# A change to a kernel

A Trainium2 kernel in raw Bass. Each change is traced through the code before it is run; then its result is given, and at the end why.

## The inputs

From the reference program:

~~~python
D_MODEL = 1024
BATCH = 1
SEQ = 1024
DEPTH = 1
RET_HEADS = 4
RET_HEAD_DIM = D_MODEL // 2 // RET_HEADS
RET_WIDTH = RET_HEADS * RET_HEAD_DIM
RET_CHUNK = 128
DN_HEADS = 4
DN_HEAD_DIM = D_MODEL // 2 // DN_HEADS
DN_WIDTH = DN_HEADS * DN_HEAD_DIM
DN_CHUNK = 64
CONV_WIDTH = 4
ROPE_THETA = 10000.0
N_GROUPS = 4
EXPERTS_PER_GROUP = 8
N_EXPERTS = N_GROUPS * EXPERTS_PER_GROUP
TOP_K = 2
D_EXPERT = D_MODEL // 2
N_MOD = 6
NORM_EPS = 1e-6
IN_COLS = 4 * RET_WIDTH + 4 * DN_WIDTH + 2 * DN_HEADS
GRID_W = 64
NA_HEAD_DIM = 64
NA_WIDTH = D_MODEL // 2
NA_HEADS = NA_WIDTH // NA_HEAD_DIM
NA_KH = 8
NA_KW = 16
GLA_HEADS = 4
GLA_VAL_WIDTH = D_MODEL - NA_WIDTH
GLA_DV = GLA_VAL_WIDTH // GLA_HEADS
GLA_DK = GLA_DV // 2
GLA_KEY_WIDTH = GLA_HEADS * GLA_DK
GLA_GATE_RANK = 16
GLA_GATE_NORM = 16.0
GLA_CHUNK = 64
D_MIX = NA_WIDTH + GLA_VAL_WIDTH
D_FF = 4 * D_MODEL
D_IN = sum(IN_SPLITS)
EPS = 1e-6
_drawn_inputs = setup_inputs
def setup_inputs(seed=0):
    out = dict(first_inputs(seed))
    for name, value in second_inputs(seed + 1).items():
        if name != "x":
            out[name + "_2"] = value
    return out
def setup_inputs(seed=0):
    import zlib
    import numpy as np
    out = dict(_drawn_inputs(seed))
    spreads = {}
    factors = {'dn_norm_w': 3.976,
     'norm2_w': 2.831,
     'b_group': 3.707,
     'b_expert': 5.624,
     'final_norm_w': 4.217,
     'ln_mix_g_2': 3.141,
     'na_rpb_2': 143.125,
     'gla_gate_bias_fwd_2': 4.309,
     'gla_gate_bias_bwd_2': 4.503,
     'gla_norm_g_2': 20.675,
     'ln_ff_g_2': 10.845,
     'ln_final_g_2': 21.625}
    for name, (base, spread) in spreads.items():
        noise = np.random.default_rng([zlib.crc32(name.encode()), seed]).standard_normal(out[name].shape)
        drawn = base * np.exp(spread * noise) if base else spread * noise
        out[name] = __import__('jax').numpy.asarray(drawn.astype(out[name].dtype))
    for name, factor in factors.items():
        out[name] = (out[name] * factor).astype(out[name].dtype)
    return out
~~~

## The kernel

This version passes the check below. Parts that the changes do not touch are left out, as marked.

~~~python
import itertools
import math
from collections import namedtuple
from contextlib import ExitStack
import numpy as np
import concourse.bass as bass
from concourse import mybir
F32 = mybir.dt.float32
I32 = mybir.dt.int32
U32 = mybir.dt.uint32
ALU = mybir.AluOpType
ACT = mybir.ActivationFunctionType
# ... lines 13 to 15 left out
T = 1024
# ... lines 17 to 26 left out
GROUPS, PER_GROUP = 4, 8
NE = GROUPS * PER_GROUP
DE = D // 2
FULLS = 2 * T // (P // 2 + 1)
BLOCKS = FULLS + NE // 2
# ... lines 32 to 43 left out
EARLY_AT, TABLES_AT, A_AT, N_AT, U_AT = 3584, 11136, 11904, 11904 + 32 * KB, 11904 + 64 * KB
def shape_constants():
# ... lines 46 to 51 left out
    c["ones"] = np.ones((P, P))
# ... lines 53 to 61 left out
    c["window"] = np.where((k >= start) & (k < start + KW), 0.0, NEG)
# ... lines 63 to 65 left out
    c["ret_mask"] = np.concatenate([np.where(i[None, :] >= j, g ** -(j + 1.0), 0.0) * DH ** -0.5 for g in gamma], 1)
# ... lines 67 to 78 left out
        m.inc = (sem, step)
# ... lines 80 to 83 left out
    def up(self):
        self.made += 1
        return Mark(self.sem, self.made * self.step, self.step)
    def now(self):
        return Mark(self.sem, self.made * self.step, self.step)
    def __call__(self, n):
        return Mark(self.sem, (self.base + n) * self.step, self.step)
class Program:
# ... lines 92 to 94 left out
        self.V, self.A, self.G = self.flag("vector_order"), self.flag("scalar_order"), self.flag("gpsimd_order")
        self.barrier = Signal(nc.alloc_semaphore("barrier"), "barrier")
    def flag(self, name, step=1, new=False):
        if name not in self.signals:
            was = None if new else next((x for x in self.spare[step] if x.name == name), None) or (self.spare[step][0] if self.spare[step] else None)
            if was is None:
                self.count += 1
                self.signals[name] = Signal(self.nc.alloc_semaphore(f"{name}_{self.count}"), name, step, alone=new)
# ... lines 103 to 106 left out
    def on(self, names, loads="", gathers="", way=""):
        names, loads, gathers = names.split(), loads.split(), gathers.split()
        made = [self.flag(n + way) for n in names] + [self.flag(n + way, 16) for n in loads] + [self.flag(n + way, 16, new=True) for n in gathers]
        return namedtuple("Signals", names + loads + gathers)(*made)
    def retire(self, signals):
        for signal in signals:
            self.signals.pop(signal.name)
            if not signal.alone:
                self.spare[signal.step].append(signal)
# ... lines 116 to 164 left out
def transposes(k, bank, src, n=4):
# ... lines 166 to 173 left out
Front = namedtuple("Front", "x xn scrap ss acc ring cT pos posf ang cnt red cos sin w qkvg mod gate1")
RING = 3
# ... lines 176 to 184 left out
def front(k, b, hT, affine, affine_rows, cols, gate2, ret_s, wz):
    s = k.on("acc_zero c_silu ada_step columns_made columns_out affine_ready squared eps_added rstd xn_ready turned_0 turned_1 half_0_out half_1_out projected "
# ... lines 187 to 195 left out
    k.retire(s)
# ... lines 197 to 243 left out
def front_ada_vector(k, s, b, q):
    v, j = k.nc.vector, q // NK
    n, loads = (q, 1) if q < NK else ((q - NK) % RING, (q - NK) // RING + 2)
    v.wait_ge(*(s.wa_0, s.wa_1, s.wa_2, s.wa_3, s.wa_4, s.wa_5, s.wa_6, s.wa_7)[n](loads))
# ... lines 248 to 253 left out
def front_vector(k, s, b, hT, affine, affine_rows, cols, gate2):
    v, V = k.nc.vector, k.V
# ... lines 256 to 260 left out
    v.wait_ge(*s.columns_made(1))
    v.tensor_copy(b.mod[:, 0:2 * NK], k.bank[0][:, 0:2 * NK]).then_inc(*s.columns_out.up().inc)
    v.wait_ge(*s.columns_out(1))
# ... lines 264 to 306 left out
def front_turned_scalar(k, s, hT, affine, i):
    a = k.nc.scalar
    a.wait_ge(*s.turned_0(i + 1))
    for f in range(4):
        src = k.bank[4 + 2 * (i % 2)][:, f * P:(f + 1) * P]
        a.activation(hT[:, f, i * P:(i + 1) * P], src, ACT.Identity, scale=affine[:, 0, f:f + 1], bias=affine[:, 1, f:f + 1]).then_inc(*s.half_0_out.up().inc)
def front_squares_scalar(k, s, b, i):
# ... lines 314 to 317 left out
    a.activation(b.scrap[:, :], b.x[:, i, :], ACT.Square, scale=D ** -0.5, accum_out=b.ss[:, i:i + 1]).then_inc(*s.squared.up().inc)
def front_rows_scalar(k, s, b, i):
# ... lines 320 to 323 left out
    a.activation(b.xn[i % 2][:, :], b.x[:, i, :], ACT.Copy, scale=b.ss[:, i:i + 1]).then_inc(*s.xn_ready.up().inc)
# ... lines 325 to 352 left out
def front_turn(k, s, b, i):
# ... lines 354 to 358 left out
    transposes(k, k.bank[4 + 2 * (i % 2)], b.xn[i % 2][:, 0:BANK]).then_inc(*s.turned_0.up().inc)
    transposes(k, k.bank[5 + 2 * (i % 2)], b.xn[i % 2][:, BANK:]).then_inc(*s.turned_1.up().inc)
def front_columns(k, b, bank, parts):
    for n, j in enumerate(parts):
        for f in range(NK):
            at = j * D + f * P
            t = k.nc.tensor.matmul(bank[:, n * NK + f:n * NK + f + 1], b.acc[:, at:at + P], k.c("ones")[:, 0:1], start=True, stop=True)
    return t
def front_tensor(k, s, b, hT):
# ... lines 368 to 371 left out
    front_columns(k, b, k.bank[0], (0, 1)).then_inc(*s.columns_made.up().inc)
    pe.wait_ge(*s.columns_out(1))
# ... lines 374 to 389 left out
def front_rest(k, s, b, n):
    pe = k.nc.tensor
    if n == 0:
        pe.wait_ge(*s.ada_step(3 * NK))
        front_columns(k, b, k.bank[4], (3, 4))
        for j in range(2 * NK):
            at = (3 + j // NK) * D + j % NK
            t = pe.matmul(k.bank[4][:, 2 * NK + j:2 * NK + j + 1], b.acc[:, at:at + D - j % NK:NK], k.c("ones")[:, 0:1], start=True, stop=True)
# ... lines 398 to 400 left out
    for at, bank in (((2 * D, 5), (2 * D + BANK, 6), (5 * D, 7)), ((5 * D + BANK, 4),))[n]:
        pe.matmul(k.bank[bank][:, :], k.c("ones"), b.acc[:, at:at + BANK], start=True, stop=True).then_inc(*s.rest_made.up().inc)
def rotary_vector(k, s, b):
    v, V = k.nc.vector, k.V
# ... lines 405 to 435 left out
def retention_signals(k):
    return k.on(RET, "wz_loaded", way="_ret")
# ... lines 438 to 440 left out
def retention(k, s, f, hT, retT, z, wz, zero, rpb_rows, conv_s, conv_b):
# ... lines 442 to 451 left out
    k.retire(s)
# ... lines 453 to 497 left out
    v, V = k.nc.vector, k.V
    gamma = [1.0 - 2.0 ** (-5.0 - h) for h in range(RH)]
    bank = k.bank[3 * n:3 * n + 3]
# ... lines 501 to 566 left out
def retention_scalar(k, s, b, f, retT, n):
    a = k.nc.scalar
    bank = k.bank[3 * n:3 * n + 3]
    for i in range(n, NT, 2):
# ... lines 571 to 578 left out
        a.activation(b.kw[n][:, :], b.o[n][:, :], ACT.Square, scale=DH ** -0.5).then_inc(*s.o_squared.up().inc)
# ... lines 580 to 587 left out
    bank = k.bank[3 * n:3 * n + 3]
# ... lines 589 to 651 left out
def delta_conv_signals(k):
    return k.on(CONV_SIGNALS, "w_0 w_1 w_ab_loaded taps_loaded a_log_loaded dt_loaded dn_norm_loaded bias_got bias_stored rpb_spread y_cleared", way="_conv")
# ... lines 654 to 666 left out
def delta_conv(k, s, b, hT, dtok, z, d, rpb_rows, bias_rows, zero, y_rows, ahead):
# ... lines 668 to 686 left out
    k.retire(s)
# ... lines 688 to 707 left out
def delta_conv_tensor(k, s, b, hT, d, ahead):
    pe = k.nc.tensor
    for n in range(12):
        channels_tensor(k, s, b.wbuf, hT, n, [s.raw_ready(2 * (n - 1))] if n >= 2 else [s.ab_taken(2)] if n else [],
                        {0: lambda: delta_gates_turn(k, s, b), LAST_CHANNELS: lambda: delta_conv_turn(k, s, b, LAST_CHANNELS - 1, ahead)}.get(n))
        if n == 1:
            pe.wait_ge(*s.g_ready(1))
            glf = d.gl[:, :, :].rearrange("p m h -> p (m h)")
            for j, table in enumerate(("until", "ones")):
# ... lines 717 to 747 left out
def delta_conv_scalar(k, s, b, dtok, d):
# ... lines 749 to 761 left out
    a.activation(u, u, ACT.Exp, scale=-1.0).then_inc(*A.up().inc)
# ... lines 763 to 791 left out
    v, V = k.nc.vector, k.V
# ... lines 793 to 881 left out
def delta_begin(k, hT, dtok, z, d, deltaT):
# ... lines 883 to 886 left out
    one, s = k.on("zeroed state_ready"), k.on(DELTA_SIGNALS, way="_0")
# ... lines 888 to 890 left out
def delta(k, dtok, z, d, deltaT, res_s, res_b, ahead):
    one, tiles, state = ahead.one, ahead.tiles, ahead.state
    s = [ahead.s] + [k.on(DELTA_SIGNALS, way=f"_{n}") for n in range(1, STREAMS)]
# ... lines 894 to 900 left out
    k.retire(one + sum(s, ()))
# ... lines 902 to 909 left out
    v, V = k.nc.vector, k.V
    bank = delta_banks(k, n)
# ... lines 912 to 975 left out
def delta_scalar(k, s, b, deltaT, n):
    a = k.nc.scalar
    bank = delta_banks(k, n)
    Y, vn, o, sq = b.eg, b.qT, b.B, b.at
    yield from pause(n * DELTA_LAG - AHEAD if n else 0)
    for c in range(NT // STREAMS):
# ... lines 982 to 1007 left out
        a.activation(sq, bank[0][:, :], ACT.Square, scale=DH ** -0.5).then_inc(*s.o_squared.up().inc)
# ... lines 1009 to 1048 left out
def delta_tensor(k, one, s, b, dtok, state, n):
    pe = k.nc.tensor
    bank = delta_banks(k, n)
    BM, U, X, Y, R, vn, o = (b.dec, b.kb), b.gb, b.qT, b.eg, b.kT, b.qT, b.B
    yield from pause(n * DELTA_LAG - AHEAD if n else 0)
    for c in range(NT // STREAMS):
# ... lines 1055 to 1060 left out
        pe.matmul(bank[0][:, :], k.c("ones"), b.gb, start=True, stop=True).then_inc(*s.g_summed.up().inc)
# ... lines 1062 to 1128 left out
Residual = namedtuple("Residual", "w x xn tmp ss gate1")
# ... lines 1130 to 1134 left out
def residual_signals(k):
    return k.on("out_made rows_gated x_added squared eps_added rstd xn_ready turned_0 turned_1 half_0_out half_1_out",
                "w_got_0 w_got_1 x_got_0 x_got_1 x_got_2 x_got_3 x_stored xn_stored_0 xn_stored_1", way="_res")
# ... lines 1138 to 1143 left out
def residual(k, s, b, retT, deltaT, hT, affine, x_out, xn_out, route_s, route_w):
    residual_sync(k, s, b, x_out, xn_out, route_s, route_w)
# ... lines 1146 to 1150 left out
    k.retire(s)
def residual_sync(k, s, b, x_out, xn_out, route_s, route_w):
# ... lines 1153 to 1156 left out
    route_load(k, route_s, route_w)
    for m in range(NT):
# ... lines 1159 to 1161 left out
        sy.dma_start(xn_out[m * P:(m + 1) * P, :], b.xn[m % 2][:, :]).then_inc(*(s.xn_stored_0, s.xn_stored_1)[m % 2].up().inc)
# ... lines 1163 to 1180 left out
def residual_turn(k, s, b, m):
# ... lines 1182 to 1185 left out
    transposes(k, k.bank[at], b.xn[m % 2][:, 0:BANK]).then_inc(*s.turned_0.up().inc)
    if m >= 2:
        pe.wait_ge(*s.half_1_out(4 * (m - 1)))
    transposes(k, k.bank[at + 1], b.xn[m % 2][:, BANK:]).then_inc(*s.turned_1.up().inc)
# ... lines 1190 to 1216 left out
def residual_scalar(k, s, b, hT, affine):
    a = k.nc.scalar
    for m in range(NT + 1):
        if m < NT:
            x, xn, ss = b.x[m][:, :], b.xn[m % 2][:, :], b.ss[:, m:m + 1]
# ... lines 1222 to 1225 left out
            a.activation(xn, x, ACT.Square, scale=D ** -0.5, accum_out=ss).then_inc(*s.squared.up().inc)
            a.wait_ge(*s.squared(m + 1))
            a.wait_ge(*s.rstd(m + 1))
            a.activation(xn, x, ACT.Copy, scale=ss).then_inc(*s.xn_ready.up().inc)
        if m:
            a.wait_ge(*s.turned_0(m))
            for f in range(4):
                src = k.bank[4 + 2 * ((m - 1) % 2)][:, f * P:(f + 1) * P]
                a.activation(hT[:, f, (m - 1) * P:m * P], src, ACT.Identity, scale=affine[:, 2, f:f + 1], bias=affine[:, 3, f:f + 1]).then_inc(*s.half_0_out.up().inc)
Route = namedtuple("Route", "wr br lg eq gp top ix ixf sel hot both a1 a2 a3 earlier cnt low left upto0 upto1 first lines whole blk ef place w2 row_of blk_of parts hp0 hp1 hb0 hb1 pos lT fresh")
# ... lines 1236 to 1242 stand in the diff
    sy.dma_start(b.w[:, :, 0:GROUPS], io["w_group"].rearrange("(k p) c -> p k c", p=P)).then_inc(*s.w_group_loaded.up().inc)
    sy.dma_start(b.w[:, :, GROUPS:], io["w_expert"].rearrange("(k p) c -> p k c", p=P)).then_inc(*s.w_expert_loaded.up().inc)
    sy.dma_start(b.b[:, 0:GROUPS], spread(io["b_group"], GROUPS)).then_inc(*s.b_group_loaded.up().inc)
    sy.dma_start(b.b[:, GROUPS:], spread(io["b_expert"], NE)).then_inc(*s.b_expert_loaded.up().inc)
def route(k, loads, weights, h2T, gates, where, tokens, experts):
    early, late = packed(k, "route", N_AT), packed(k, "route", N_AT + 144 * KB)
    b = Route(weights.w, weights.b, early("logits", NT, NL), early("eq", NT, NE), early("gp", NT, 8), early("top", NT, 8), early("ix", NT, 8, dt=U32),
              early("ixf", NT, 8), early("sel", NT, PER_GROUP), late("hot", 2, NT, NE), early("both", NT, NE), late("a1", NT), late("a2", NT), late("a3", NT),
              early("earlier", NT + 1, NE), early("cnt", NE, NT), early("low", NE), early("left", NE), early("upto0", 2, NE + 16), early("upto1", 2, NE + 16),
# ... lines 1252 to 1264 stand in the diff
        at += -at % 32
        made = k.at(f"{stage}_{name}", at, P, *shape, dt=dt)
        at += 4 * math.prod(shape)
        return made
    return area
def route_tensor(k, s, loads, b, h2T):
    pe = k.nc.tensor
    pe.wait_ge(*loads.w_group_loaded(1))
    pe.wait_ge(*loads.w_expert_loaded(1))
    thin_projection(k, b.wr, h2T, NL, 4).then_inc(*s.columns_made.up().inc)
    for m in range(NT):
        side = thin_side(m // 4, NL)
        pe.wait_ge(*s.columns_out(m // 4 + 1))
        t = pe.transpose(k.bank[6 * (m // 4)][:, m * NL:(m + 1) * NL], b.lT[side, m * P:(m + 1) * P], k.c("ident")[side, side])
    t.then_inc(*s.logits_made.up().inc)
    pe.wait_ge(*s.chosen_ready(1))
    flat = lambda ap: ap.rearrange("p m e -> p (m e)")
# ... lines 1282 to 1289 stand in the diff
            t = pe.matmul(k.bank[3][:, 0:BLOCKS], (b.hp0, b.hp1)[j][:, :], (b.hb0, b.hb1)[j][:, :], start=n + j == 0, stop=n + j == NT)
            t.then_inc(*s.places_read.up().inc)
def route_scalar(k, s, b):
    a = k.nc.scalar
    for h in range(2):
        side = thin_side(h, NL)
        a.wait_ge(*s.columns_made(1))
        a.activation(b.lT[side, h * BANK:(h + 1) * BANK], k.bank[4 + h][side, :], ACT.Copy).then_inc(*s.columns_out.up().inc)
    a.wait_ge(*s.group_shifted(1))
# ... lines 1299 to 1305 stand in the diff
    v.wait_ge(*V.now())
    picked = b.both[:, :, :].rearrange("p m (g e) -> p m g e", g=GROUPS)
    v.tensor_tensor(picked, lg[:, :, GROUPS:].rearrange("p m (g e) -> p m g e", g=GROUPS), wide(b.eq[:, :, 0:GROUPS], 3, PER_GROUP), ALU.mult).then_inc(*V.up().inc)
    v.wait_ge(*V.now())
    v.tensor_reduce(b.sel[:, :, :], picked.rearrange("p m g e -> p m e g"), AX.X, ALU.add).then_inc(*V.up().inc)
# ... lines 1311 to 1322 left out
    v.tensor_tensor(a2, top[:, :, 1:2].squeeze(2), top[:, :, 0:1].squeeze(2), ALU.subtract).then_inc(*s.ratio_ready.up().inc)
    v.wait_ge(*s.ratio_exp(1))
    v.scalar_tensor_tensor(a3, a2, 1.0, a1, ALU.add, ALU.mult).then_inc(*V.up().inc)
    v.wait_ge(*V.now())
    v.reciprocal(gates[:, :, 0:1].squeeze(2), a3).then_inc(*V.up().inc)
    v.wait_ge(*V.now())
    v.tensor_tensor(gates[:, :, 1:2].squeeze(2), gates[:, :, 0:1].squeeze(2), a2, ALU.mult).then_inc(*V.up().inc)
    for j in range(2):
        v.tensor_tensor(b.hot[:, j], wide(k.c("row")[:, 0:NE], 1, NT), ixf[:, :, j:j + 1].broadcast_to([P, NT, NE]), ALU.is_equal).then_inc(*V.up().inc)
    v.wait_ge(*V.now())
    v.tensor_tensor(b.both[:, :, :], b.hot[:, 0], b.hot[:, 1], ALU.add).then_inc(*V.up().inc)
    v.memset(b.earlier[:, 0, :], 0.0).then_inc(*V.up().inc)
    for n in range(NT):
# ... lines 1336 to 1342 stand in the diff
            at = 2 * n + j
            if at >= 2:
                v.wait_ge(*s.places_read(at - 1))
            v.tensor_scalar((b.hp0, b.hp1)[j][:, :], k.c("row"), b.row_of[:, n, j:j + 1], None, ALU.is_equal).then_inc(*V.up().inc)
            v.tensor_scalar((b.hb0, b.hb1)[j][:, :], k.c("row")[:, 0:BLOCKS], b.blk_of[:, n, j:j + 1], k.c("token")[:, n:n + 1],
                            ALU.is_equal, ALU.mult).then_inc(*s.places_ready.up().inc)
# ... lines 1349 to 1355 stand in the diff
    v.wait_ge(*s.logits_made(1))
    v.wait_ge(*loads.b_group_loaded(1))
    v.wait_ge(*loads.b_expert_loaded(1))
    for h in range(2):
        src = k.bank[6 * h][:, 4 * h * NL:4 * (h + 1) * NL].rearrange("p (m e) -> p m e", e=NL)
# ... lines 1361 to 1368 left out
    for n in range(NT):
        v.max_index(ix[:, n, :], top[:, n, :], gp[:, n, :]).then_inc(*V.up().inc)
    v.wait_ge(*V.now())
    v.tensor_copy(ixf[:, :, 0:1], ix[:, :, 0:1]).then_inc(*V.up().inc)
    v.tensor_tensor(gp[:, :, 0:GROUPS], gp[:, :, 0:GROUPS], top[:, :, 0:1].broadcast_to([P, NT, GROUPS]), ALU.subtract).then_inc(*s.group_shifted.up().inc)
# ... lines 1374 to 1380 stand in the diff
    v.tensor_scalar(b.low[:, :], rows, -float(P // 2), None, ALU.add).then_inc(*V.up().inc)
    v.memset(b.upto0[:, :, 0:16], 0.0).then_inc(*V.up().inc)
    v.memset(b.upto1[:, :, 0:16], 0.0).then_inc(*V.up().inc)
    v.wait_ge(*V.now())
    v.tensor_tensor(b.cnt[:, :, :], b.low[:, :].unsqueeze(2).broadcast_to([P, NE, NT]), wide(k.c("steps"), 1, NE), ALU.is_gt).then_inc(*V.up().inc)
# ... lines 1386 to 1394 left out
    v.tensor_copy(b.first[:, :, :], b.upto0[:, :, 16:]).then_inc(*V.up().inc)
    for n, d in enumerate((1, 2, 4, 8, 16)):
        src, dst = ((b.upto0, b.upto1), (b.upto1, b.upto0))[n % 2]
        v.wait_ge(*V.now())
        v.tensor_tensor(dst[:, :, 16:], src[:, :, 16:], src[:, :, 16 - d:16 - d + NE], ALU.add).then_inc(*V.up().inc)
# ... lines 1400 to 1405 stand in the diff
    v.wait_ge(*V.now())
# ... lines 1407 to 1415 stand in the diff
    v.tensor_tensor(b.fresh[:, :], b.ef[:, 1:SAME], b.ef[:, 0:SAME - 1], ALU.is_gt).then_inc(*V.up().inc)
    v.wait_ge(*V.now())
    v.scalar_tensor_tensor(b.fresh[:, :], b.ef[:, 1:SAME], float(NE), b.fresh[:, :], ALU.is_lt, ALU.mult).then_inc(*V.up().inc)
# ... lines 1419 to 1425 stand in the diff
    return known
def route_places_vector(k, s, b, where):
    v, V = k.nc.vector, k.V
    ranks = k.bank[1][:, 0:NT * NE].rearrange("p (m e) -> p m e", m=NT)
    in_full, in_half, place = b.lines[:, 0, :], b.lines[:, 1, :], b.place[:, :, :]
    v.tensor_scalar(in_half, b.first[:, 1, :], float(P // 2), float(FULLS * P), ALU.mult, ALU.add).then_inc(*V.up().inc)
# ... lines 1432 to 1448 left out
    v.tensor_copy(where[:, :, :], b.pos[:, :, :]).then_inc(*V.up().inc)
    v.wait_ge(*V.now())
    v.tensor_scalar(b.parts[:, 0], where[:, :, :], P - 1, None, ALU.bitwise_and).then_inc(*V.up().inc)
    v.tensor_scalar(b.parts[:, 1], where[:, :, :], 7, None, ALU.logical_shift_right).then_inc(*V.up().inc)
# ... lines 1453 to 1457 left out
ROWS_AHEAD = 6
SETS = 3
KNOWN = FULLS + NE + 3
SAME = 15
def experts_units():
    order = [(0, False), (1, False)]
    for g in range(NE // 2):
        order += [(FULLS + g, True), (g + 2, False)]
    order += [(g, False) for g in range(NE // 2 + 2, FULLS)]
# ... lines 1467 to 1471 left out
UNITS = experts_units()
UNIT_OF_LOAD = [u for u, (_, loads, _) in enumerate(UNITS) for _ in loads]
def experts_pass(k, scale, shift, tokens, experts, known, xn, ys, indices, begin_next):
    n_at = lambda kb: N_AT + kb * KB
    sets = [[k.at(f"e_w{j}_{n}", n_at(48 * n + 16 * j), P, NK, DE) for j in range(2)] + [k.at(f"e_w2_{n}", n_at(48 * n + 32), P, DE // P, D)] for n in range(SETS)]
    b = Experts(*([w[j] for w in sets] for j in range(3)), [k.at(f"e_rows{n}", A_AT + 4 * n * KB, P, D) for n in range(ROWS_AHEAD)],
                k.at("e_idx", n_at(158), P, BLOCKS + 1, 8, dt=U32),
                [k.at(f"e_xsT{n}", n_at(144 + 4 * n), P, NK, P) for n in range(2)], k.at("e_act", n_at(152), P, DE), k.at("e_hid", n_at(154), P, DE),
                k.at("e_hidT", n_at(156), P, DE), [k.at(f"e_y{n}", A_AT + (24 + 4 * n) * KB, P, D) for n in range(2)])
    s = k.on("idx_ready up_made half_0_turned hid_turned half_1_turned down_made silu_ready hidT_out half_0_out y_out_a hid_ready half_1_out y_out_v",
# ... lines 1482 to 1491 stand in the diff
    begin_next()
    k.meet()
    for signal, step in ((s.half_0_turned, 1), (s.half_1_turned, 1), (s.half_0_out, 4), (s.half_1_out, 4)):
        signal.made = signal.base + step * (BLOCKS + 1)
    return s
def used_blocks(engine, experts):
    at = FULLS + NE
    return [engine.value_load(experts[0:1, at + n:at + n + 1], min_val=0, max_val=(NE, NE, 2 * NE)[n]) for n in range(3)]
def group_used(used, at):
    column, _, pair = UNITS[min(at, BLOCKS - 1)]
    return used[2] > (2 * (column - FULLS) if pair else max(2 * (column - 2), 0))
def unit_used(used, unit):
    column, _, pair = unit
    return used[1] > 2 * (column - FULLS) if pair else used[0] > column
def experts_loaded(s):
    return (s.up_loaded_0, s.up_loaded_1, s.up_loaded_2), (s.gate_loaded_0, s.gate_loaded_1, s.gate_loaded_2), (s.down_loaded_0, s.down_loaded_1, s.down_loaded_2)
def experts_sync(k, s, b, experts, known):
    sy = k.nc.sync
    sy.wait_ge(*known)
    used = used_blocks(sy, experts)
    experts_load_group(k, s, b, experts, used, 0)
# ... lines 1513 to 1515 left out
def experts_load_group(k, s, b, experts, used, at):
# ... lines 1517 to 1519 left out
    with sy.If(group_used(used, at)):
        for u in range(at, min(at + 2, BLOCKS)):
            experts_load(k, s, b, experts, used, u)
        experts_load_group(k, s, b, experts, used, at + 2)
    with sy.Else():
        first = UNITS[at][1][0]
        for got in experts_loaded(s):
            for n in range(SETS):
                before, after = (len([x for x in loads if x % SETS == n]) for loads in (range(first), range(first, len(UNIT_OF_LOAD))))
# ... lines 1529 to 1531 left out
def experts_load(k, s, b, experts, used, u):
    sy, io = k.nc.sync, k.io
    up, gate, down = experts_loaded(s)
    column, loads, pair = UNITS[u]
    there = unit_used(used, UNITS[u])
    if not pair and 1 < column < SAME:
        there = sy.value_load(experts[0:1, KNOWN + column - 1:KNOWN + column], min_val=0, max_val=1) > 0
    tables = [2 * column - FULLS + h if pair else column for h in range(len(loads))]
    which = [sy.value_load(experts[0:1, table:table + 1], min_val=0, max_val=NE - 1) for table in tables]
    for load, e in zip(loads, which):
# ... lines 1542 to 1549 left out
    for load, e in zip(loads, which):
        n = load % SETS
        if load >= SETS:
            sy.wait_ge(*s.down_made(UNIT_OF_LOAD[load - SETS] + 1))
            sy.wait_ge(*down[n](load // SETS))
        rows = io["w2"][ds(e, 1)].squeeze(0).rearrange("(k p) f -> p k f", p=P)
# ... lines 1556 to 1570 stand in the diff
    if at >= ROWS_AHEAD:
        g.wait_ge(*s.half_1_turned(at - ROWS_AHEAD + 1))
        g.wait_ge(*got(at // ROWS_AHEAD))
    g.indirect_dma_start(out=b.rows[n][:, :], out_offset=None, in_=xn[:, :],
                         in_offset=bass.IndirectOffsetOnAxis(ap=b.idx[:, column, 0:1], axis=0)).then_inc(*got.up().inc)
def experts_gather_group(k, s, b, xn, used, at):
    g = k.nc.gpsimd
    experts_gather(k, s, b, xn, at)
    if at == BLOCKS - 1:
        experts_gather(k, s, b, xn, BLOCKS)
        experts_gathers_done(k, s, BLOCKS + 1)
        return
    with g.If(group_used(used, at)):
        experts_gather(k, s, b, xn, at + 1)
        experts_gather_group(k, s, b, xn, used, at + 2)
    with g.Else():
        experts_gathers_done(k, s, at + 1)
def experts_gathers_done(k, s, issued):
    for n, got in enumerate(experts_rows_got(s)):
        k.nc.gpsimd.wait_ge(*got(len(range(n, issued, ROWS_AHEAD))))
def experts_turn(k, s, b, at, half):
    out = (s.half_0_turned, s.half_1_turned)[half]
    for q in range(4):
        f = half * 4 + q
        t = k.nc.tensor.transpose(k.bank[half][:, q * P:(q + 1) * P], b.rows[at % ROWS_AHEAD][:, f:f + D - NK + 1:NK], k.c("ident"))
# ... lines 1596 to 1599 left out
def experts_blocks(engine, used, work, skip, rest, at=0):
# ... lines 1601 to 1603 left out
    with engine.If(group_used(used, at)):
        for u in range(at, end):
            with engine.If(unit_used(used, UNITS[u])):
# ... lines 1607 to 1609 left out
        experts_blocks(engine, used, work, skip, rest, end)
    with engine.Else():
        rest(at, BLOCKS - at)
def experts_matmul(pe, out, xT, weights, start, stop):
    if len(weights) == 1:
        return pe.matmul(out, xT, weights[0], start=start, stop=stop)
    for h, w in enumerate(weights):
# ... lines 1617 to 1625 stand in the diff
        experts_turn(k, s, b, 0, half)
    def work(at):
        n, loads = at % 2, UNITS[at][1]
        sets = [load % SETS for load in loads]
        for load in loads:
# ... lines 1631 to 1633 left out
        for part in range(2):
            cols = slice(part * HALF, (part + 1) * HALF)
            for j, w in enumerate((b.w1, b.w3)):
                if part == 0 and j:
                    for load in loads:
# ... lines 1639 to 1646 left out
        for part in range(2):
# ... lines 1648 to 1651 left out
            if part == 0:
                pe.wait_ge(*got[(at + 1) % ROWS_AHEAD]((at + 1) // ROWS_AHEAD + 1))
                experts_turn(k, s, b, at + 1, 0)
                experts_turn(k, s, b, at + 1, 1)
        for load in loads:
# ... lines 1657 to 1667 left out
    def skip(at):
        pe.wait_ge(*s.half_0_out(4 * (at + 1)))
        pe.wait_ge(*s.half_1_out(4 * (at + 1)))
        pe.wait_ge(*got[(at + 1) % ROWS_AHEAD]((at + 1) // ROWS_AHEAD + 1))
# ... lines 1672 to 1684 left out
    experts_blocks(pe, used, work, skip, rest)
def experts_rows_out(k, s, b, n, half, scale, shift):
    for q in range(4):
        f = half * 4 + q
        dst, src = b.xsT[n][:, f, :], k.bank[half][:, q * P:(q + 1) * P]
        if half:
# ... lines 1691 to 1699 stand in the diff
    def work(at):
        n = at % 2
        if at >= 2:
            a.wait_ge(*stored[n](at // 2))
        for part in range(2):
            a.wait_ge(*s.up_made(4 * at + 2 * part + 1))
            if at:
                a.wait_ge(*s.hid_ready(2 * (at - 1) + part + 1))
            a.activation(b.act[:, part * HALF:(part + 1) * HALF], experts_up_bank(k, part, 0), ACT.Silu).then_inc(*s.silu_ready.up().inc)
        for part in range(2):
            a.wait_ge(*s.hid_turned(2 * at + part + 1))
            a.activation(b.hidT[:, part * HALF:(part + 1) * HALF], k.bank[2 + part][:, 0:HALF], ACT.Copy).then_inc(*s.hidT_out.up().inc)
        a.wait_ge(*s.half_0_turned(at + 2))
        experts_rows_out(k, s, b, 1 - n, 0, scale, shift)
        a.wait_ge(*s.down_made(at + 1))
        a.activation(b.y[n][:, 0:BANK], k.bank[5][:, :], ACT.Copy).then_inc(*s.y_out_a.up().inc)
        a.wait_ge(*s.y_out_a(at + 1))
        a.wait_ge(*s.y_out_v(at + 1))
        a.dma_start(ys[UNITS[at][0] * P:(UNITS[at][0] + 1) * P, :], b.y[n][:, :]).then_inc(*stored[n].up().inc)
    def skip(at):
        a.wait_ge(*s.up_made(4 * at))
        a.wait_ge(*s.half_0_turned(at + 2))
        experts_rows_out(k, s, b, 1 - at % 2, 0, scale, shift)
        a.drain()
        a.sem_inc(s.silu_ready.sem, 2)
        a.sem_inc(s.hidT_out.sem, 2)
        a.sem_inc(s.y_out_a.sem, 1)
        a.sem_inc(stored[at % 2].sem, 16)
    def rest(at, blocks):
        a.drain()
        a.sem_inc(s.silu_ready.sem, 2 * blocks)
        a.sem_inc(s.hidT_out.sem, 2 * blocks)
        a.sem_inc(s.half_0_out.sem, 4 * blocks)
        a.sem_inc(s.y_out_a.sem, blocks)
        for n in range(min(blocks, 2)):
            a.sem_inc(stored[(at + n) % 2].sem, 16 * ((blocks + 1 - n) // 2))
# ... lines 1736 to 1744 stand in the diff
    def work(at):
        n = at % 2
        for part in range(2):
            cols = slice(part * HALF, (part + 1) * HALF)
            v.wait_ge(*s.silu_ready(2 * at + part + 1))
            v.wait_ge(*s.up_made(4 * at + 2 * part + 2))
            if at:
                v.wait_ge(*s.hid_turned(2 * at))
            v.tensor_tensor(b.hid[:, cols], b.act[:, cols], experts_up_bank(k, part, 1), ALU.mult).then_inc(*s.hid_ready.up().inc)
        v.wait_ge(*s.half_1_turned(at + 2))
        experts_rows_out(k, s, b, 1 - n, 1, scale, shift)
        v.wait_ge(*s.down_made(at + 1))
        if at >= 2:
            v.wait_ge(*stored[n](at // 2))
        v.tensor_copy(b.y[n][:, BANK:], k.bank[6][:, :]).then_inc(*s.y_out_v.up().inc)
    def skip(at):
        v.wait_ge(*s.up_made(4 * at))
        v.wait_ge(*s.half_1_turned(at + 2))
        experts_rows_out(k, s, b, 1 - at % 2, 1, scale, shift)
        v.drain()
        v.sem_inc(s.hid_ready.sem, 2)
        v.sem_inc(s.y_out_v.sem, 1)
    def rest(at, blocks):
        v.drain()
        v.sem_inc(s.hid_ready.sem, 2 * blocks)
        v.sem_inc(s.half_1_out.sem, 4 * blocks)
        v.sem_inc(s.y_out_v.sem, blocks)
    experts_blocks(v, used, work, skip, rest)
Mix = namedtuple("Mix", "x y idx xn ss norm_w gate2 nT w qkvr cols gates where")
# ... lines 1774 to 1776 left out
def mix_areas(k, cols, gates, where, gate2):
    u = lambda kb: U_AT + int(kb * KB)
    return Mix([k.at(f"x_tile{n}", u(80 + 4 * n), P, D) for n in range(4)], [[k.at(f"y{n}_{j}", u(48 + 8 * n + 4 * j), P, D) for j in range(2)] for n in range(2)],
# ... lines 1780 to 1783 left out
               k.at("qkvr", u(0), P, NT, 3 * BANK), cols, gates, where)
def mix_signals(k):
    return k.on("x_summed squared_1 rstd_1 x_normed squared_2 rstd_2 xn_ready turned_0 turned_1 half_0_out half_1_out projected r_out qk_out v_out idx_ready eps_added",
                "x_got_0 x_got_1 x_got_2 x_got_3 x_stored_0 x_stored_1 x_stored_2 x_stored_3 w_got_0 w_got_1 w_got_2 norm_got", "y0_got_0 y1_got_0 y0_got_1 y1_got_1", way="_mix")
# ... lines 1788 to 1814 left out
def mix_indices(k, s, b):
    g = k.nc.gpsimd
    for i in range(NT):
        for j in range(2):
            g.tensor_copy(b.idx[2 * i + j][:, :], b.where[:, i, j:j + 1]).then_inc(*s.idx_ready.up().inc)
# ... lines 1820 to 1856 left out
def mix_vector_rows(k, s, b, i):
    v, V, n = k.nc.vector, k.V, i % 2
    y0, y1, x, gt = b.y[n][0][:, :], b.y[n][1][:, :], b.x[i % 4][:, :], b.gates[:, i, :]
# ... lines 1860 to 1896 left out
def mix_scalar_rows(k, s, b, x_dram, x_out, i):
    a, x, xn = k.nc.scalar, b.x[i % 4][:, :], b.xn[i % 2][:, :]
# ... lines 1899 to 1905 left out
    a.activation(xn, x, ACT.Square, scale=D ** -0.5, accum_out=b.ss[:, 4 * i:4 * i + 1]).then_inc(*s.squared_1.up().inc)
# ... lines 1907 to 1909 left out
    a.activation(xn, x, ACT.Square, scale=D ** -0.5, accum_out=b.ss[:, 4 * i + 1:4 * i + 2]).then_inc(*s.squared_2.up().inc)
    a.wait_ge(*s.squared_2(i + 1))
    a.wait_ge(*s.rstd_2(i + 1))
    a.activation(xn, x, ACT.Copy, scale=b.ss[:, 4 * i + 1:4 * i + 2]).then_inc(*s.xn_ready.up().inc)
def mix_scalar_turned(k, s, b, i):
    a = k.nc.scalar
    a.wait_ge(*s.turned_0(i + 1))
    for f in range(4):
        a.activation(b.nT[:, f, i * P:(i + 1) * P], k.bank[6][:, f * P:(f + 1) * P], ACT.Identity, scale=b.cols[:, 2, f:f + 1]).then_inc(*s.half_0_out.up().inc)
# ... lines 1919 to 1926 left out
def mix_turn(k, s, b, i):
# ... lines 1928 to 1932 left out
    transposes(k, k.bank[6], b.xn[i % 2][:, 0:BANK]).then_inc(*s.turned_0.up().inc)
    transposes(k, k.bank[7], b.xn[i % 2][:, BANK:]).then_inc(*s.turned_1.up().inc)
# ... lines 1935 to 1951 left out
def decay_signals(k):
    return k.on("up_zero z_made z_out la_made la_biased la_part la_soft la_ready", "gates_got", way="_decay")
def decay_prefetch(k, s, b):
# ... lines 1955 to 1958 left out
    for n, way in enumerate(("fwd", "bwd")):
        for h in range(2):
            sy.dma_start(b.gu[thin_side(h, 2 * RANK), n * KW2:(n + 1) * KW2][n * RANK:(n + 1) * RANK, :], io[f"gate_up_{way}"]).then_inc(*s.gates_got.up().inc)
        sy.dma_start(b.gbias[:, n * KW2:(n + 1) * KW2], spread(io[f"gate_bias_{way}"], KW2)).then_inc(*s.gates_got.up().inc)
    sy.dma_start(b.ng[:, :], io["gla_norm_g"].unsqueeze(1)).then_inc(*s.gates_got.up().inc)
def decay(k, s, b, mix_s, nT):
# ... lines 1965 to 1981 left out
        bank = k.bank[(m + 2) % 6]
# ... lines 1983 to 1989 left out
    for n in range(2):
# ... lines 1991 to 1994 left out
        a.activation(t, t, ACT.Exp, scale=-1.0).then_inc(*s.la_part.up().inc)
# ... lines 1996 to 2010 left out
def gla(k, mix_s, mix_b, decay_s, decay_b, bias_rows, near):
    s = [k.on(GLA, way="_fwd"), k.on(GLA, way="_bwd")]
    d = k.on("unit_made unit_out", "wv_got wqk_0 wqk_1 val_odd_got bias_got", way="_near")
# ... lines 2014 to 2035 left out
    k.retire(s[0] + s[1])
# ... lines 2037 to 2063 left out
        bank = k.bank[6 + u % 2]
# ... lines 2065 to 2101 left out
    v, V = k.nc.vector, k.V
    bank = k.bank[3 * n:3 * n + 3]
# ... lines 2104 to 2166 left out
def gla_scalar(k, s, b, qkvr, ng, n):
    a = k.nc.scalar
    bank = k.bank[3 * n:3 * n + 3]
    for _ in range(2 * n):
        yield
    for r in range(NT):
# ... lines 2173 to 2177 left out
        a.activation(b.eb[:, :], bank[0][:, 0:KW2], ACT.Exp, scale=1.0 / 16.0).then_inc(*s.eb_ready.up().inc)
        a.activation(b.enb[:, :], bank[0][:, 0:KW2], ACT.Exp, scale=-1.0 / 16.0).then_inc(*s.enb_ready.up().inc)
        if r:
            a.wait_ge(*s.state_ready(2 * RH * r))
        a.activation(b.dec[:, :, :], bank[1][:, 0:4].rearrange("p (a b) -> p a b", b=2), ACT.Exp, scale=1.0 / 16.0).then_inc(*s.dec_ready.up().inc)
        yield
        a.wait_ge(*s.ek_diff(c))
        a.activation(b.ek[:, :], b.ek[:, :], ACT.Exp, scale=1.0 / 16.0).then_inc(*s.ek_ready.up().inc)
# ... lines 2186 to 2192 left out
        a.activation(qkvr[:, i, 0:BANK], bank[0][:, :], ACT.Copy, scale=ng[:, 0:1]).then_inc(*s.mix_out.up().inc)
# ... lines 2194 to 2215 left out
    bank = k.bank[3 * n:3 * n + 3]
# ... lines 2217 to 2282 left out
def neighbourhood(k, d, b):
    k.nc.vector.wait_ge(*d.bias_got(1))
    s = k.on("q_ready scored neg_max exp_ready sum_inverse weights_ready rows_turned pT_out av_made mix_out")
# ... lines 2286 to 2290 left out
    k.retire(s + d)
# ... lines 2292 to 2296 left out
def near_scalar(k, s, b, n):
    a, q2, sc, st = k.nc.scalar, b.q2[n], b.sc[n], b.st[n]
    yield from pause(n)
    for u, i, p in near_rows(n):
# ... lines 2301 to 2303 left out
        a.activation(q2[0:W, 0:W], b.qkT[0:W, p, at], ACT.Copy, scale=NAD ** -0.5).then_inc(*k.A.up().inc)
        a.activation(q2[W:P, W:P], b.qkT[W:P, p, at], ACT.Copy, scale=NAD ** -0.5).then_inc(*s.q_ready.up().inc)
# ... lines 2306 to 2313 left out
    v, V, sc, st = k.nc.vector, k.V, b.sc[n], b.st[n]
# ... lines 2315 to 2344 left out
    pe, bank = k.nc.tensor, k.bank[n]
# ... lines 2346 to 2366 left out
Out = namedtuple("Out", "x xn ss hT n_qkT qkvr cols sums")
# ... lines 2368 to 2373 left out
def out_signals(k):
    return k.on("mixed_summed squared eps_added rstd xn_ready turned_0 turned_1 half_0_out half_1_out",
                "x_got_0 x_got_1 x_got_2 x_got_3 x_got_4 x_got_5 x_got_6 x_got_7", way="_out")
# ... lines 2377 to 2394 left out
def out_turn(k, s, b, mlp_s, m):
# ... lines 2396 to 2404 left out
    transposes(k, k.bank[at], b.xn[m % 2][:, 0:BANK]).then_inc(*s.turned_0.up().inc)
    transposes(k, k.bank[at + 1], b.xn[m % 2][:, BANK:]).then_inc(*s.turned_1.up().inc)
# ... lines 2407 to 2423 left out
def out_turned_scalar(k, s, b, m):
    a = k.nc.scalar
    a.wait_ge(*s.turned_0(m + 1))
    for f in range(4):
        src = k.bank[out_turn_banks(m)][:, f * P:(f + 1) * P]
        a.activation(b.hT[:, f, m * P:(m + 1) * P], src, ACT.Identity, scale=b.cols[:, 3, f:f + 1]).then_inc(*s.half_0_out.up().inc)
# ... lines 2430 to 2445 left out
def out_row_scalar(k, s, b, mlp_s, m):
    a, x, xn, ss = k.nc.scalar, b.x[m][:, :], b.xn[m % 2][:, :], b.ss[:, m:m + 1]
# ... lines 2448 to 2450 left out
    a.activation(xn, x, ACT.Square, scale=D ** -0.5, accum_out=ss).then_inc(*s.squared.up().inc)
    a.wait_ge(*s.squared(m + 1))
    a.wait_ge(*s.rstd(m + 1))
    a.activation(xn, x, ACT.Copy, scale=ss).then_inc(*s.xn_ready.up().inc)
# ... lines 2455 to 2481 left out
def mlp_signals(k):
    return k.on("product_made copied relu_ready added u_ready w_summed h_summed u_summed x_added squared eps_added rstd row_ready",
                "w_got_0 w_got_1 w_got_2 w_got_3 norm_got half_stored rest_stored", way="_mlp")
# ... lines 2485 to 2538 left out
def mlp_operands(b, hT, ph):
# ... lines 2540 to 2543 left out
    tokens = (quadrant(xT, 0, 0), quadrant(xT, 1, 0), sums[1], sums[0], quadrant(xT, 0, 1), s4, quadrant(xT, 1, 1))
    return tokens, (b11, b21, e2, e1, b12, b22, b21)
TURN_AFTER = {(0, 6, 0): (0, 1), (0, 6, 1): (2,), (0, 6, 2): (3,), (1, 0, 1): (4,), (1, 0, 2): (5,), (1, 0, 3): (6,), (1, 1, 0): (7,)}
def mlp_tensor(k, s, b, out_s, out_b):
    pe = k.nc.tensor
    for ph in range(PHASES):
        tokens, weights = mlp_operands(b, out_b.hT, ph)
        for step in range(STEPS):
            mlp_step_waits(k, s, out_s, ph, step)
            x, w = tokens[step], weights[step]
# ... lines 2554 to 2591 left out
def mlp_scalar(k, s, b, x, out):
# ... lines 2593 to 2603 left out
    for at in range(NT):
# ... lines 2605 to 2607 left out
        a.activation(b.sq[:, :], x[at][:, :], ACT.Square, scale=D ** -0.5, accum_out=b.ss[:, at:at + 1]).then_inc(*s.squared.up().inc)
# ... lines 2609 to 2714 left out
def load_constants(k, kept, early, cols):
    s = k.on("", "constants_loaded")
# ... lines 2717 to 2721 left out
    k.retire(s)
def build(nc, io, out):
    with ExitStack() as ctx:
        k = Program(nc, ctx, io)
        sb = lambda name, *shape, dt=F32: ctx.enter_context(k.area(name, shape, dt))
        k.bank = [ctx.enter_context(nc.psum_tensor(f"bank{n}", [P, BANK], F32)) for n in range(8)]
# ... lines 2728 to 2739 left out
        affine, gates = k.at("affine", TABLES_AT, P, 4, NK), k.at("gates", TABLES_AT + 128, P, NT, 2)
        where, tokens = k.at("where", TABLES_AT + 192, P, NT, 2, dt=U32), k.at("tokens", TABLES_AT + 256, P, BLOCKS + 1, dt=U32)
        experts = k.at("experts", TABLES_AT + 448, P, KNOWN + SAME - 1, dt=I32)
# ... lines 2743 to 2751 left out
        retention(k, ret_s, b, hT, retT, z, wz, zero, rpb_rows, conv_s, conv_b)
        ahead = delta_begin(k, hT, dtok, z, d, deltaT)
        delta_conv(k, conv_s, conv_b, hT, dtok, z, d, rpb_rows, bias_rows, zero, y_rows, ahead)
        res_s = residual_signals(k)
        delta(k, dtok, z, d, deltaT, res_s, res_b, ahead)
# ... lines 2757 to 2767 stand in the diff
        near_s = gla(k, mix_s, mix_b, decay_s, decay_b, bias_rows, near)
        k.retire(mix_s + decay_s + experts_s)
        out_s, out_b = out_signals(k), out_areas(k, near, mix_b.qkvr, cols)
        mlp_s, mlp_b = mlp_signals(k), mlp_areas(k)
        out_prefetch(k, mlp_s, mlp_b)
# ... lines 2773 to 2807 left out
~~~

## The check

Each version is built for the chip and then run in the instruction-level simulator with its race detector on. The run must end, and the outputs must be finite and agree with the reference within bounds. A version can fail by a data race, a semaphore race, a deadlock, NaN or inf, wrong values, a read of memory that it has not written, or a refusal by the build. The simulator fills memory that was never written with NaN and refuses most reads of bytes that still belong to an earlier tile.

## Change 1, to the kernel above

~~~diff
--- before.py
+++ after.py
@@ -1236,7 +1236,7 @@
 NL = GROUPS + NE
 RouteWeights = namedtuple("RouteWeights", "w b")
 def route_loads(k):
-    return k.on("", "w_group_loaded w_expert_loaded b_group_loaded b_expert_loaded", way="_route"), \
+    return k.on("counts_ready counts_laid", "w_group_loaded w_expert_loaded b_group_loaded b_expert_loaded", way="_route"), \
         RouteWeights(k.at("route_w", front_at(82), P, NK, NL), k.at("route_b", front_at(84), P, NL))
 def route_load(k, s, b):
     sy, io = k.nc.sync, k.io
@@ -1252,13 +1252,15 @@
               late("first", 2, NE), late("lines", 2, NE), late("whole", NE), early("blk", FULLS + NE, NE), early("ef", FULLS + NE), late("place", NT, NE),
               late("w2", NT, NE), late("row_of", NT, 2), late("blk_of", NT, 2), late("parts", 2, NT, 2, dt=U32), late("hp0", P), late("hp1", P), late("hb0", BLOCKS),
               late("hb1", BLOCKS), late("pos", NT, 2), early("lT", T), early("fresh", SAME - 1))
-    s = k.on("columns_made columns_out logits_made group_shifted group_exp ratio_ready ratio_exp chosen_ready ranks_made counts_ready counts_laid places_ready places_read")
+    s = k.on("columns_made columns_out logits_made group_shifted group_exp ratio_ready ratio_exp chosen_ready ranks_made places_ready places_read")
     route_tensor(k, s, loads, b, h2T)
     route_scalar(k, s, b)
-    known = route_vector(k, s, loads, b, gates, where, tokens, experts)
+    total = route_vector(k, s, loads, b, gates, where, tokens)
     k.meet(sync=False)
     k.retire(s)
-    return known
+    k.nc.tensor.wait_ge(*loads.counts_ready(1))
+    k.nc.tensor.matmul(k.bank[5][:, 0:FULLS + NE], k.c("ones"), b.ef[:, :], start=True, stop=True).then_inc(*loads.counts_laid.up().inc)
+    return route_tables_vector(k, loads, b, total, experts)
 def packed(k, stage, at):
     def area(name, *shape, dt=F32):
         nonlocal at
@@ -1282,8 +1284,6 @@
     pe.matmul(k.bank[1][:, 0:NT * NE], k.c("before"), flat(b.both[:, :, :]), start=True, stop=False)
     pe.matmul(k.bank[1][:, 0:NT * NE], k.c("ones"), flat(b.earlier[:, 0:NT, :]), start=False, stop=True)
     pe.matmul(k.bank[2][:, 0:NE], k.c("ones"), b.earlier[:, NT, :], start=True, stop=True).then_inc(*s.ranks_made.up().inc)
-    pe.wait_ge(*s.counts_ready(1))
-    pe.matmul(k.bank[5][:, 0:FULLS + NE], k.c("ones"), b.ef[:, :], start=True, stop=True).then_inc(*s.counts_laid.up().inc)
     for n in range(NT):
         for j in range(2):
             pe.wait_ge(*s.places_ready(2 * n + j + 1))
@@ -1299,7 +1299,7 @@
     a.activation(b.gp[:, :, 0:GROUPS], b.gp[:, :, 0:GROUPS], ACT.Exp).then_inc(*s.group_exp.up().inc)
     a.wait_ge(*s.ratio_ready(1))
     a.activation(b.a2[:, :], b.a2[:, :], ACT.Exp).then_inc(*s.ratio_exp.up().inc)
-def route_vector(k, s, loads, b, gates, where, tokens, experts):
+def route_vector(k, s, loads, b, gates, where, tokens):
     v, V = k.nc.vector, k.V
     lg, gp, top, ix, ixf, a1, a2, a3 = b.lg, b.gp, b.top, b.ix, b.ixf, b.a1[:, :], b.a2[:, :], b.a3[:, :]
     route_groups_vector(k, s, loads, b)
@@ -1336,7 +1336,7 @@
         v.wait_ge(*V.now())
         m = s.chosen_ready.up() if n == NT - 1 else V.up()
         v.tensor_tensor(b.earlier[:, n + 1, :], b.earlier[:, n, :], b.both[:, n, :], ALU.add).then_inc(*m.inc)
-    known = route_blocks_vector(k, s, b, experts)
+    total = route_blocks_vector(k, s, b)
     route_places_vector(k, s, b, where)
     for n in range(NT):
         for j in range(2):
@@ -1349,7 +1349,7 @@
     v.wait_ge(*s.places_read(2 * NT))
     v.tensor_copy(tokens[:, 0:BLOCKS], k.bank[3][:, 0:BLOCKS]).then_inc(*V.up().inc)
     v.memset(tokens[:, BLOCKS:], 0).then_inc(*V.up().inc)
-    return known
+    return total
 def route_groups_vector(k, s, loads, b):
     v, V = k.nc.vector, k.V
     lg, gp, top, ix, ixf = b.lg, b.gp, b.top, b.ix, b.ixf
@@ -1374,7 +1374,7 @@
     v.wait_ge(*s.group_exp(1))
     v.tensor_reduce(b.a1[:, :], gp[:, :, 0:GROUPS], AX.X, ALU.add).then_inc(*V.up().inc)
     v.tensor_tensor(b.eq[:, :, 0:GROUPS], wide(k.c("row")[:, 0:GROUPS], 1, NT), ixf[:, :, 0:1].broadcast_to([P, NT, GROUPS]), ALU.is_equal).then_inc(*V.up().inc)
-def route_blocks_vector(k, s, b, experts):
+def route_blocks_vector(k, s, b):
     v, V = k.nc.vector, k.V
     rows, row = k.bank[2][:, 0:NE], k.c("row")
     v.wait_ge(*s.ranks_made(1))
@@ -1400,6 +1400,9 @@
     total = dst[:, :, 16:]
     v.wait_ge(*V.now())
     v.tensor_tensor(b.first[:, :, :], total, b.first[:, :, :], ALU.subtract).then_inc(*V.up().inc)
+    return total
+def route_tables_vector(k, s, b, total, experts):
+    v, V = k.nc.vector, k.V
     v.tensor_scalar(b.blk[:, 0:2, :], total, k.c("token")[:, 0:1], None, ALU.is_le).then_inc(*V.up().inc)
     v.wait_ge(*V.now())
     v.tensor_reduce(b.left[:, 0:2], b.blk[:, 0:2, :], AX.X, ALU.add).then_inc(*V.up().inc)
@@ -1407,9 +1410,9 @@
     v.tensor_scalar(b.ef[:, 0:FULLS], k.c("ident")[:, 0:FULLS], b.left[:, 0:1], None, ALU.mult).then_inc(*V.up().inc)
     v.tensor_scalar(b.ef[:, FULLS:], k.c("ident")[:, 0:NE], b.left[:, 1:2], None, ALU.mult).then_inc(*s.counts_ready.up().inc)
     v.tensor_copy(experts[:, FULLS + NE:FULLS + NE + 2], total[:, :, NE - 1:NE].squeeze(2)).then_inc(*V.up().inc)
-    v.tensor_scalar(b.a3[:, 0:1], total[:, 0, NE - 1:NE], 2.0, -4.0, ALU.mult, ALU.add).then_inc(*V.up().inc)
-    v.wait_ge(*V.now())
-    v.tensor_tensor(b.a3[:, 0:1], b.a3[:, 0:1], total[:, 1, NE - 1:NE], ALU.max).then_inc(*V.up().inc)
+    v.tensor_scalar(b.low[:, 0:1], total[:, 0, NE - 1:NE], 2.0, -4.0, ALU.mult, ALU.add).then_inc(*V.up().inc)
+    v.wait_ge(*V.now())
+    v.tensor_tensor(b.low[:, 0:1], b.low[:, 0:1], total[:, 1, NE - 1:NE], ALU.max).then_inc(*V.up().inc)
     v.wait_ge(*s.counts_laid(1))
     v.tensor_copy(b.ef[:, :], k.bank[5][:, 0:FULLS + NE]).then_inc(*V.up().inc)
     v.wait_ge(*V.now())
@@ -1419,7 +1422,7 @@
     v.wait_ge(*V.now())
     v.tensor_copy(experts[:, KNOWN:], b.fresh[:, :]).then_inc(*V.up().inc)
     v.tensor_scalar(b.ef[:, :], b.ef[:, :], float(NE - 1), None, ALU.min).then_inc(*V.up().inc)
-    v.tensor_copy(experts[:, KNOWN - 1:KNOWN], b.a3[:, 0:1]).then_inc(*V.up().inc)
+    v.tensor_copy(experts[:, KNOWN - 1:KNOWN], b.low[:, 0:1]).then_inc(*V.up().inc)
     v.wait_ge(*V.now())
     known = V.up()
     v.tensor_copy(experts[:, 0:FULLS + NE], b.ef[:, :]).then_inc(*known.inc)
@@ -1482,10 +1485,10 @@
              "up_loaded_0 up_loaded_1 up_loaded_2 gate_loaded_0 gate_loaded_1 gate_loaded_2 down_loaded_0 down_loaded_1 down_loaded_2 y_stored_0 y_stored_1",
              "rows_got_0 rows_got_1 rows_got_2 rows_got_3 rows_got_4 rows_got_5")
     experts_sync(k, s, b, experts, known)
-    experts_gpsimd(k, s, b, tokens, experts, xn, indices)
-    experts_tensor(k, s, b, experts)
-    experts_scalar(k, s, b, experts, scale, shift, ys)
-    experts_vector(k, s, b, experts, scale, shift)
+    experts_gpsimd(k, s, b, tokens, experts, known, xn, indices)
+    experts_tensor(k, s, b, experts, known)
+    experts_scalar(k, s, b, experts, known, scale, shift, ys)
+    experts_vector(k, s, b, experts, known, scale, shift)
     k.nc.sync.wait_ge(*s.down_made(BLOCKS))
     k.nc.sync.wait_ge(*s.y_out_a(BLOCKS))
     k.nc.sync.wait_ge(*s.y_out_v(BLOCKS))
@@ -1556,15 +1559,15 @@
         sy.dma_start(b.w2[n][:, :, :], rows, cond=there, bounds_check="skip_entire_dma").then_inc(*down[n].up().inc)
 def experts_rows_got(s):
     return (s.rows_got_0, s.rows_got_1, s.rows_got_2, s.rows_got_3, s.rows_got_4, s.rows_got_5)
-def experts_gpsimd(k, s, b, tokens, experts, xn, indices):
+def experts_gpsimd(k, s, b, tokens, experts, known, xn, indices):
     g = k.nc.gpsimd
-    used = used_blocks(g, experts)
     g.tensor_copy(b.idx[:, :, 0:1].squeeze(2), tokens[:, :]).then_inc(*s.idx_ready.up().inc)
     g.wait_ge(*s.idx_ready(1))
     for at in range(ROWS_AHEAD):
         experts_gather(k, s, b, xn, at)
     indices()
-    experts_gather_group(k, s, b, xn, used, ROWS_AHEAD)
+    g.wait_ge(*known)
+    experts_gather_group(k, s, b, xn, used_blocks(g, experts), ROWS_AHEAD)
 def experts_gather(k, s, b, xn, at):
     g, n = k.nc.gpsimd, at % ROWS_AHEAD
     got, column = experts_rows_got(s)[n], UNITS[at][0] if at < BLOCKS else BLOCKS
@@ -1617,9 +1620,10 @@
         tokens = slice(h * P // 2, (h + 1) * P // 2)
         t = pe.matmul(out[tokens, :], xT[:, tokens], w, start=start, stop=stop)
     return t
-def experts_tensor(k, s, b, experts):
+def experts_tensor(k, s, b, experts, known):
     pe = k.nc.tensor
     (up, gate, down), got = experts_loaded(s), experts_rows_got(s)
+    pe.wait_ge(*known)
     used = used_blocks(pe, experts)
     pe.wait_ge(*got[0](1))
     for half in range(2):
@@ -1691,9 +1695,10 @@
             k.nc.vector.tensor_scalar(dst, src, scale[:, f:f + 1], shift[:, f:f + 1], ALU.mult, ALU.add).then_inc(*s.half_1_out.up().inc)
         else:
             k.nc.scalar.activation(dst, src, ACT.Identity, scale=scale[:, f:f + 1], bias=shift[:, f:f + 1]).then_inc(*s.half_0_out.up().inc)
-def experts_scalar(k, s, b, experts, scale, shift, ys):
+def experts_scalar(k, s, b, experts, known, scale, shift, ys):
     a = k.nc.scalar
     stored = (s.y_stored_0, s.y_stored_1)
+    a.wait_ge(*known)
     used = used_blocks(a, experts)
     a.wait_ge(*s.half_0_turned(1))
     experts_rows_out(k, s, b, 0, 0, scale, shift)
@@ -1736,9 +1741,10 @@
     experts_blocks(a, used, work, skip, rest)
     for n in range(2):
         a.wait_ge(*stored[n].now())
-def experts_vector(k, s, b, experts, scale, shift):
+def experts_vector(k, s, b, experts, known, scale, shift):
     v = k.nc.vector
     stored = (s.y_stored_0, s.y_stored_1)
+    v.wait_ge(*known)
     used = used_blocks(v, experts)
     v.wait_ge(*s.half_1_turned(1))
     experts_rows_out(k, s, b, 0, 1, scale, shift)
@@ -2757,11 +2763,11 @@
         route_s, route_w = route_loads(k)
         residual(k, res_s, res_b, retT, deltaT, hT, affine, x_rows[0], xn_rows, route_s, route_w)
         known = route(k, route_s, route_w, hT, gates, where, tokens, experts)
-        k.retire(route_s)
         mix_s, mix_b, decay_s, decay_b = mix_signals(k), mix_areas(k, cols, gates, where, gate2), decay_signals(k), decay_areas(k)
         experts_s = experts_pass(k, affine_rows[:, 0, :], affine_rows[:, 1, :], tokens, experts, known, xn_rows, y_rows,
                                  lambda: mix_indices(k, mix_s, mix_b), lambda: mix_prefetch(k, mix_s, mix_b, x_rows[0]))
         decay_prefetch(k, decay_s, decay_b)
+        k.retire(route_s)
         near = near_areas(k)
         mix(k, mix_s, mix_b, x_rows[0], x_rows[1], y_rows)
         decay(k, decay_s, decay_b, mix_s, mix_b.nT)
~~~

### Trace

1. The hunks in order.
   - `route_loads`: two step-1 flags, `counts_ready` and `counts_laid`, join the `_route` signals.
   - `route`: those flags leave `s`. After `k.meet(sync=False)` and `k.retire(s)`, TensorE waits and writes bank 5 columns 0:63, then `route_tables_vector` is issued.
   - `packed` context only. `route_tensor`: the wait and the bank 5 matmul are removed.
   - `route_vector` drops `experts`, and returns `total`.
   - `route_blocks_vector` is split after the subtraction into `first`. The second half uses `blk`, `left`, `ef`, `fresh`, `experts`, with `b.low[:, 0:1]` in place of `b.a3[:, 0:1]`.
   - `experts_pass` hands `known` to GpSimd, TensorE, ScalarE and VectorE. GpSimd moves `used_blocks` behind the first six gathers and `indices()`.
   - `build`: `k.retire(route_s)` moves behind `experts_pass` and `decay_prefetch`.

2. Names. `k.on` builds `namedtuple("Signals", names + loads + gathers)`, so `loads.counts_ready` and `loads.w_group_loaded` both exist. `route_load` uses only the loads, by name. `route_tables_vector(k, s, b, total, experts)` is called with `(k, loads, b, total, experts)`, so its `s.counts_ready` is `loads.counts_ready`. All five callers and definitions with `known` agree in argument order. `total` in `route_blocks_vector` is `dst[:, :, 16:]`; for the last trip n = 4 the pair is `(upto0, upto1)`, so it is `upto1`.

3. Is there a cycle? VectorE passes the meet, then issues `blk`, `left`, and `ef` with `counts_ready`. TensorE passes the meet and waits `counts_ready(1)`, one increment above the base. Its matmul raises `counts_laid`, VectorE waits `counts_laid(1)` and goes on to `known`. Sync, TensorE, ScalarE and GpSimd wait for `known` and hold nothing that VectorE needs before it. The TensorE wait for `known` stands after the matmul in its stream. No cycle.

4. Which bytes stay live past the meet? FULLS = 2048 // 65 = 31, NE = 32, BLOCKS = 47, NT = 8, NL = 36. `early` starts at N_AT. Its larger parts are lg 1152, eq 1024, both 1024, earlier 1152, cnt 1024, two upto of 384, blk 8064, ef 252, lT 4096; with the small ones it is about 20 KB, so N_AT to N_AT + 20 KB. `late` starts at N_AT + 144 KB and is under 8 KB. The tables use `upto1`, `blk`, `left`, `ef`, `low` and `fresh`, every one made by `early`. The old `a3` is made by `late`, under `e_xsT`; the new code no longer reads it.

5. Can an expert write reach the early bytes while the tables run?
   - Sync's first weight set is n_at(0) to n_at(48), right over them, but `experts_sync` opens with `sy.wait_ge(*known)`.
   - GpSimd writes `e_idx` at n_at(158), 48 · 8 · 4 = 1536 bytes, outside both areas.
   - The six early gathers write `e_rows` at A_AT to A_AT + 24 KB, and N_AT is A_AT + 32 KB, so they stay below.
   - `mix_indices` writes `b.idx` of Mix, whose address is in a left-out line. It was already written while sync could fill set 0, which covers all the early bytes, so an overlap there would have collided before the change.
   - ScalarE and VectorE write `e_xsT` only after their own wait for `known`.
   Closed by those waits and offsets.

6. Does `known` cover every last reader of the early bytes? The final instruction `v.tensor_copy(experts[:, 0:FULLS + NE], b.ef[:, :])` carries it. The copies from `fresh` and `low` are before `v.wait_ge(*V.now())`, so they have finished. The matmul's read of `ef` ended before `counts_laid`. Yes.

7. Who reads `experts`, and when? `used_blocks` loads columns 63, 64 and 65. Columns 63:65 come from the copy of `total`, 65 (KNOWN - 1 = 65) from `b.low`. GpSimd: `g.wait_ge(*known)` precedes `used_blocks(g, experts)`. TensorE, ScalarE and VectorE each have the wait one line above theirs; sync had it. The gathers for 0 to 5 use `UNITS[at][0]` and `b.idx`, not `used`, so the move costs nothing there. `known` is a value of the VectorE order semaphore, raised by VectorE only, so a wait for that count has one source.

8. `tokens` and `where`, read by GpSimd without `known`: both are written in `route_vector` (`tokens` copy and memset, `where` in places), still before the meet. That ordering is unchanged. The meet's own lines are left out.

9. `low` as scratch. Its last printed reader is the `cnt` comparison; the five `upto` trips with `V.now()` waits follow. In the tables it is written, `V.now()` is awaited, it is maxed in place, and its copy into `experts` follows later `V.now()` waits. By the Trainium skill's VectorE page, program order does not make a same-engine read-after-write on VectorE safe; such a wait does, and each is present. In the printed lines `low` is not needed again as a count.

10. `left`, `blk` and `ef` are now written after `route_places_vector` instead of before it. Could places read their old results? Some of its lines are left out. Its printed lines use `first`, `lines`, `place`, `pos`, `where` and `parts`; the values the tables produce go to `experts`, which places no longer receives and did not receive before. If places read `left`, the passing order would have handed it the table's overwritten columns. If it used `upto1` as scratch, `total` would change; nothing printed does so.

11. Bank 5. The thin projection writes banks 4 and 5, and ScalarE copies them out with `columns_out`; TensorE waits `columns_out(2)` for m = 4. The new matmul writes 63 fp32 columns, 252 bytes, with `start=True, stop=True`, all inside one bank. The Trainium skill's PSUM page makes any two engines on one bank and quadrant at once an error. VectorE reads bank 5 only behind `counts_laid`. TensorE next writes behind `known`, and ScalarE's `down` copy from bank 5 is far later. No meeting. The removed place in `route_tensor` had no other dependants: the `places` loop waits its own `places_ready`, and places read bank 1, not 5.

12. Semaphore reuse. `counts_ready` and `counts_laid` are taken before the residual, and their uses follow the route meet, so older increments on those semaphores lie behind it. They cannot return to `spare` until `k.retire(route_s)`, after the meet that ends `experts_pass`. That is likely why the retirement moved: no later `k.on` can take `counts_ready` while TensorE's wait is still open. The late retirement keeps four step-16 semaphores out of `spare`, at most four more allocations. The total is not printed, so it cannot be summed; the growth is small.

13. Reuse of `s`: its flags are retired right after the meet as before, and none of them is used by the tables. `experts_pass` may reuse them. VectorE's tables raise only `V` and `counts_ready`, so nothing left running increments a retired flag.

14. Operands. `total` is [P, 2, NE] with a scalar from `token`; `low[:, 0:1]` is [P, 1] fp32 as `a3[:, 0:1]` was. The constants `ident`, `token` and `ones` lie below A_AT. All reads are of written bytes.

15. Weighing. No fault is found in printed lines. The riskiest new access is the table work in the `early` bytes after the meet, under expert weight set 0; it is closed by `sy.wait_ge(*known)` and by `low` replacing `a3`. What remains is unseen: the meet, places' middle lines, the allocation order of spare semaphores. The forecast is that the change passes.

Verdict before the run: it passes the check (chance of passing: 86 in 100).

### Result

The version failed with a data race.

~~~text
RaceCondition: Single-core race (core 0)
READ(route_first_1_5547) without proper synchronization with prior op WRITE(route_first_1_5547) which is DVE instruction #691, but this READ is only synchronized with DVE instructions through #690.
Prior Instruction I-5756 : DVE TensorTensor wait:S[vector_order_1]>=191 out=[dt.float32@route_first_1_5547_set:[[64, 128], [1, 64]]] in=[dt.float32@route_upto1_1_5546_set+16:[[96, 128], [48, 2], [1, 32]], dt.float32@route_first_1_5547_set:[[64, 128], [1, 64]]] op=AluOpType.subtract  update:S[vector_order_1]++1
Current Instruction I-5757 : DVE TensorScalarPtr out=[dt.float32@route_lines_1_5548_set+32:[[64, 128], [1, 32]]] in=[dt.float32@route_first_1_5547_set+32:[[64, 128], [1, 32]], 64, 3968] op0=AluOpType.mult reverse0=False op1=AluOpType.add reverse1=False apply_transpose=False is_tensor_scalar_addr=False is_scalar_tensor_tensor=False is_tensor_tensor_scan=False negate_second_output=False  update:S[vector_order_1]++1
~~~

## Trying a fix

The message says that DVE instruction #691, the `ALU.subtract` that writes `b.first` (I-5756, which itself waits for `vector_order_1` >= 191), is not awaited by I-5757. That next instruction is the first one of `route_places_vector`: it reads `b.first[:, 1, :]` and writes `in_half` with 64 and 3968. It is ordered only with DVE instructions through #690. Before the change, the table lines stood between the two, and their first `v.wait_ge(*V.now())`, after the `blk` comparison, covered the subtraction as well. The split at `def route_tables_vector` moved those waits behind places. The repair has to await the subtraction before places reads it. A wait at the end of `route_blocks_vector` does this for every line of places. The moved tables need none at their start, since `total` was awaited before the subtraction.

~~~diff
--- before.py
+++ after.py
@@ -1401,4 +1401,5 @@
     v.wait_ge(*V.now())
     v.tensor_tensor(b.first[:, :, :], total, b.first[:, :, :], ALU.subtract).then_inc(*V.up().inc)
+    v.wait_ge(*V.now())
     return total
 def route_tables_vector(k, s, b, total, experts):
~~~

The wait counts every `V` increment up to the subtraction, all made by earlier VectorE instructions, so it cannot deadlock, and it orders `first` and all earlier results before places. It adds no semaphore and no bytes. The risk left is a second fault that the first one hid: a left-out line of places that uses `upto1`, or the tables running behind the meet beside the experts' first work. The printed waits for `known` cover the latter, so a pass is likely. Chance of passing: 88 in 100.

The patched version passed the check.

The run confirms that the patched version passes the check; it was not run on a chip. The one added wait cures the fault, because the subtraction has completed before any line of places starts. The later place of the tables and of the bank 5 matmul is kept. No other printed place needs the same repair.

## Why change 1 failed

The rule comes from the Trainium skill's VectorE page: program order and the DRAIN between instructions do not make a same-engine read-after-write safe. The reader needs a wait on the writer's completion or an explicit drain between the two, and a reader of the tail that the previous instruction wrote was measured stale on trn2. Here the reader takes the last 32 of 64 columns, so a chip run is exposed to wrong block positions (not run).

The trace in hindsight. Step 10 reached the new neighbourhood but asked the wrong question. It noted that the tables now come after `route_places_vector`, listed `first` among what places uses, and checked only whether places wants the old `left`, `blk` or `ef`, or disturbs `total`. It did not ask what now stands between the write of `b.first` and its first read.

Step 9 had stated the needed rule, but applied it only to `low`. No step took the moved block's waits and asked which other results they had covered.

Step 12 also undercounts, with no part in the failure: the late retirement holds back the step-1 flags `counts_ready` and `counts_laid` as well as the four load flags, so up to six more allocations are possible, not four.

The printed code was enough. The new `return total` comes directly after the subtraction, `route_vector` calls `route_places_vector(k, s, b, where)` on the next line, and the printed opening of that function has no wait. Step 15 ranked the `early` bytes as the main risk, and the chance of 86 was far too high.

To carry over. When a block of instructions of one engine is moved or removed, list the waits it carried and check which earlier writes they completed for the instructions that now follow directly. A `V.now()` wait covers everything counted before it, not only its own block.
